# A change to a kernel

A Trainium2 kernel in Tile. Each change is traced through the code before it is run; then its result is given, and at the end why.

## The inputs

From the reference program:

~~~python
D_MODEL = 2048
BATCH = 1
SEQ = 256
DEPTH = 1
DEC_BATCH = 1
DEC_SEQ = 32
PAST_LEN = 128
CHUNK = 64
QBLK = 128
N_MEM = 256
EPS = 1e-6
A_HEADS = 8
A_KV_HEADS = 2
A_HEAD_DIM = 128
A_WIDTH = A_HEADS * A_HEAD_DIM
A_KV_WIDTH = A_KV_HEADS * A_HEAD_DIM
IDX_HEADS = 16
IDX_DIM = 64
TOPK_MAX = 256
IDX_SCALE = (IDX_DIM * IDX_HEADS) ** -0.5
B_WIDTH = 2048
B_HEAD_DIM = 64
B_HEADS = B_WIDTH // B_HEAD_DIM
B_GROUPS = 4
B_HPG = B_HEADS // B_GROUPS
B_STATE = 128
B_CONV = 4
B_CONV_DIM = B_WIDTH + 2 * B_GROUPS * B_STATE
M_HEADS = 4
M_HEAD_DIM = 256
M_WIDTH = M_HEADS * M_HEAD_DIM
N_BRANCH = 3
IN_SPLITS = (A_WIDTH, A_KV_WIDTH, A_KV_WIDTH, IDX_HEADS * IDX_DIM, IDX_DIM, IDX_HEADS, A_WIDTH,
             B_WIDTH, B_CONV_DIM, B_HEADS, M_WIDTH, M_WIDTH, N_BRANCH * D_MODEL)
IN_COLS = sum(IN_SPLITS)
kernel_name = 'dsa_ssd_gated_parallel_streaming_step'
_first_inputs = setup_inputs
_narrow_inputs = setup_inputs
~~~

The reference program's inputs, by name, type and shape:

~~~text
x_prompt: float32 [1, 256, 2048]
x_sample: float32 [1, 32, 2048]
mem_prompt: float32 [1, 256, 2048]
cache_attn_k: float32 [1, 1, 128, 2, 128]
cache_attn_v: float32 [1, 1, 128, 2, 128]
cache_idx_k: float32 [1, 1, 128, 64]
state_conv: float32 [1, 1, 3, 3072]
state_ssm: float32 [1, 1, 32, 64, 128]
cache_mem_k: float32 [1, 1, 256, 4, 256]
cache_mem_v: float32 [1, 1, 256, 4, 256]
norm_in: float32 [1, 2048]
w_in: float32 [1, 2048, 17008]
conv_w: float32 [1, 4, 3072]
conv_b: float32 [1, 3072]
dt_bias: float32 [1, 32]
a_log: float32 [1, 32]
d_skip: float32 [1, 32]
ssm_norm: float32 [1, 2048]
norm_mem: float32 [1, 2048]
w_mem_kv: float32 [1, 2048, 2048]
w_pa: float32 [1, 1024, 2048]
w_pb: float32 [1, 2048, 2048]
w_pm: float32 [1, 1024, 2048]
w_o: float32 [1, 2048, 2048]
norm_final: float32 [2048]
~~~

## The kernel

This version passes the check below. Parts that the changes do not touch are left out, as marked.

~~~python
from contextlib import ExitStack
import concourse.bass as bass
import concourse.tile as tile
from concourse import mybir
from concourse._compat import with_exitstack
F32 = mybir.dt.float32
F32R = mybir.dt.float32r
AF = mybir.ActivationFunctionType
OP = mybir.AluOpType
AX = mybir.AxisListType
P = 128
TP = 256
TS = 32
T = TP + TS
EPS = 1e-6
NEG = -1e30
NOADM = -3e38
SENT = -3.4e38
FMAX = 3.4028234663852886e38
COLS = ((0, 128, 128), (128, 256, 128), (256, 288, 32))
N_MQ, N_IQ, N_AK, N_AV, N_AQ, N_MZ, N_XBC, N_G = 8, 8, 2, 2, 8, 8, 24, 16
class Names:
    pass
@with_exitstack
def step_kernel(ctx, tc, ins, outs):
    nc = tc.nc
    V, S, G, PE = nc.vector, nc.scalar, nc.gpsimd, nc.tensor
    PS = bass.MemoryType.PSUM
    const = ctx.enter_context(tc.tile_pool(name="const", bufs=1))
    wpool = ctx.enter_context(tc.tile_pool(name="wpool", bufs=3))
    big = ctx.enter_context(tc.tile_pool(name="big", bufs=1))
    tmp = ctx.enter_context(tc.tile_pool(name="tmp", bufs=6))
    evp = ctx.enter_context(tc.tile_pool(name="evp", bufs=4))
    stp = ctx.enter_context(tc.tile_pool(name="stp", bufs=12))
    psum = ctx.enter_context(tc.tile_pool(name="psum", bufs=3, space=PS))
    dram = ctx.enter_context(tc.tile_pool(name="dram", bufs=1, space=bass.MemoryType.DRAM))
    ctx.enter_context(tc.manual_schedule())
    def ps():
        return psum.tile([P, 512], F32, tag="ps", bufs=3, name="ps")
    def sd():
        return psum.tile([P, 512], F32, tag="sd", bufs=5, name="sd")
    def t2(n=512):
        return tmp.tile([P, n], F32, tag="t2", name="t2")
    def ev(n=T):
        return evp.tile([P, n], F32, tag="ev", name="ev")
    def st(n=8):
        return stp.tile([P, n], F32, tag="st", name="st")
    SHIFT = {"A": 160, "B": 32, "E": 224, "F": 32}
    def slot(tag, shape, dt=F32):
        o = SHIFT.get(tag, 0) // 4
        n = {"E": 2304, "F": 2304, "G": 2304, "H": 2304}.get(tag, 4608)
        t = big.tile([P, n + o], dt, tag=tag, name=tag)
        m = 1
        for d in shape[1:]:
            m *= d
        t = t[:, o:o + m]
        return t if len(shape) == 2 else t.rearrange("p (a b) -> p a b", a=shape[1])
    def mm(out, lhsT, rhs, start=True, stop=True):
        PE.matmul(out, lhsT, rhs, start=start, stop=stop)
    N = Names()
# ... lines 61 to 64 left out
    def high():
        return const.tile([P, 4616], F32R, name="xh", tag="xh")[:, 0:4608].rearrange("p (k t) -> p k t", k=16)
    xh = high()
    xl = const.tile([P, 16, T], F32R, name="xl", tag="xl")
    X = (xh, xl)
    S.preload_act_table_set("natural_log_exp_and_others")
    g_mem = const.tile([P, 16], F32, name="g_mem")
    S.dma_start(g_mem, ins["cols"][:, 0:16])
    nc.sync.dma_start(N.memraw[:, 0:1], ins["memT"][:, 0:1])
    cols = const.tile([P, 288], F32, name="cols")
# ... lines 75 to 78 left out
    eps = const.tile([P, 1], F32, name="eps")
    V.memset(eps, EPS)
    ones = const.tile([P, P], F32, name="ones")
    G.memset(ones, 1.0)
    ident = const.tile([P, P], F32, name="ident")
    warm = sd()
    for _ in range(10):
        mm(warm[:, 0:P], ones, ones)
    G.affine_select(ident, ones, pattern=[[1, P]], compare_op=OP.is_equal, fill=0.0, base=0,
                    channel_multiplier=-1)
    tri = const.tile([P, P], F32, name="tri")
    G.affine_select(tri, ones, pattern=[[1, P]], compare_op=OP.is_ge, fill=0.0, base=0,
                    channel_multiplier=-1)
    def rsqrt(v, p, n, size):
        r, u = t2(n), t2(n)
        S.activation(r, p, AF.Ln, scale=1.0 / size, bias=eps)
        V.tensor_scalar(v, p, 1.0 / size, EPS, OP.mult, OP.add)
        S.activation(r, r, AF.Exp, scale=-0.5)
        V.scalar_tensor_tensor(u, r, -0.5, r, OP.mult, OP.mult)
        V.tensor_tensor(u, u, v, OP.mult)
        V.scalar_tensor_tensor(v, u, 1.5, r, OP.add, OP.mult)
    def sumsq(acc, src, first, eng=G):
        if first:
            eng.tensor_tensor(acc, src, src, OP.mult)
        else:
            q = ev(acc.shape[1])
            eng.tensor_tensor(q, src, src, OP.mult)
            eng.tensor_tensor(acc, acc, q, OP.add)
    def split_hi(dst, k, src):
        S.activation(dst[0][:, k], src, AF.Copy)
    def split_lo(dst, k, src):
        V.tensor_tensor(dst[1][:, k], src, dst[0][:, k].bitcast(F32), OP.subtract)
    jobs = []
    conv = []
    state = {"c": 0}
    EVEN_ODD = (0, 2, 4, 6, 1, 3, 5, 7)
# ... lines 115 to 143 left out
    def mv_block(c, evac, get):
        box = {}
        for j in range(8):
            def go(wh, wl, j=j):
# ... lines 148 to 158 left out
                if j == 7:
                    evac(box["p"])
            jobs.append((ins["w_mv"][c, j], [P, 2, 512], go))
    def hook(f):
        jobs.append((None, None, f))
    def convert():
        i = state["c"]
        if i >= len(jobs):
            return
        state["c"] += 1
        ap, shape, go = jobs[i]
        if ap is None:
            if shape == "now":
                go()
            else:
                conv.append((None, None, go))
            return convert()
        raw = wpool.tile(shape, F32, tag="wr", name="wr")
        nc.sync.dma_start(raw, ap)
        wh = wpool.tile([P, 1088], F32R, tag="wh", name="wh")
        wl = wpool.tile([P, 1088], F32R, tag="wl", name="wl")
        if shape == [P, 8, P]:
            wh, wl = (bass.AP(tensor=w.tensor, offset=w.offset, ap=[w.ap[0], [544, 2], [P, 4], [1, P]])
                      for w in (wh, wl))
            raw = raw.rearrange("p (k e) c -> p e k c", e=2)
        elif len(shape) == 3:
            wh, wl = (w[:, 0:shape[1] * shape[2]].rearrange("p (a b) -> p a b", b=shape[2]) for w in (wh, wl))
        else:
            wh, wl = (w[:, 0:shape[1] * shape[2] * shape[3]].rearrange("p (a b c) -> p a b c", a=shape[1], b=shape[2])
                      for w in (wh, wl))
        S.activation(wh, raw, AF.Copy)
        V.tensor_tensor(wl, raw, wh.bitcast(F32), OP.subtract)
        conv.append((wh, wl, go))
    queue, active = [], []
    width = {"n": 2}
    def side(*gens):
        queue.extend(gens)
    chains = []
    clock = {"t": 0}
    def turn(key, gap):
        while clock["t"] < clock.get(key, 0):
            yield
        clock[key] = clock["t"] + gap
    def later(*fs):
        chains.append(list(fs))
    def step():
        clock["t"] += 1
# ... lines 206 to 217 left out
        while queue and len(active) < width["n"]:
            g = queue.pop(0)
            try:
                active.append([g, (next(g) or 1) - 1])
            except StopIteration:
                pass
    done = {}
    def mark(n):
        done[n] = done.get(n, 0) + 1
    def need(n, k=1):
        while done.get(n, 0) < k:
            yield
    def drain():
        while queue or active or chains:
            step()
    def run():
        while conv:
            wh, wl, go = conv.pop(0)
            if wh is None:
                go()
                continue
            convert()
            go(wh, wl)
            step()
    N.mkT = slot("E", [P, 8, 256])
    N.mv = slot("F", [P, 2, 1024])
    N.mr = evp.tile([P, 258], F32, tag="ya", bufs=2, name="mr")
    N.xr = evp.tile([P, T], F32, tag="ya", bufs=2, name="xr")
    def mem_load(k0, n, eng=None):
        (eng or nc.sync).dma_start(N.memraw[:, k0:k0 + n], ins["memT"][:, k0:k0 + n])
    def mem_split(k0, n):
        for k in range(k0, k0 + n):
            g = g_mem[:, k:k + 1]
            S.activation(N.memh[:, k], N.memraw[:, k], AF.Copy, scale=g)
            V.scalar_tensor_tensor(N.meml[:, k], N.memraw[:, k], g, N.memh[:, k].bitcast(F32),
                                   OP.mult, OP.subtract)
    def mem_squares():
        yield 2
        N.macc = t2()
        for i in range(8):
            m = N.memraw[:, 2 * i:2 * i + 2].rearrange("p k t -> p (k t)")
            q = N.macc if i == 0 else t2()
            S.activation(q, m, AF.Square)
            if i:
                V.tensor_tensor(N.macc, N.macc, q, OP.add)
            yield
        V.tensor_tensor(N.macc[:, 0:256], N.macc[:, 0:256], N.macc[:, 256:512], OP.add)
        mark("macc")
    def mem_rstd():
        assert done["macc"]
        p = sd()
        mm(p[:, 0:256], ones, N.macc[:, 0:256])
        for m in range(2):
            mm(p[:, 256 + m:257 + m], N.macc[:, m * P:m * P + P], ones[:, 0:1])
        rsqrt(N.mr, p[:, 0:258], 258, 2048)
    def ev_mk(s):
        def f(p):
            if s < 6:
                S.activation(N.mkT[:, s], p, AF.Copy)
                if s == 5:
                    mem_rstd()
                return
            if s == 6:
                for a in (0, 3):
                    V.tensor_tensor(N.mkT[:, a:a + 3], N.mkT[:, a:a + 3],
                                    N.mr[:, None, 0:256].to_broadcast([P, 3, 256]), OP.mult)
            V.tensor_tensor(N.mkT[:, s], p, N.mr[:, 0:256], OP.mult)
            if s == 7:
                G.dma_start(outs["mem_k"], N.mkT)
        return f
    def mk_rows(k0, nk, box):
        def go(wh, wl):
            if k0 == 0:
                box["p"] = [sd()[:, 0:256] for _ in range(4)]
            for n, (w, m) in enumerate(((wh, N.memh), (wh, N.meml), (wl, N.memh))):
                for i in range(nk):
                    for s in range(4):
                        mm(box["p"][s], w[:, i, P * s:P * s + P], m[:, k0 + i], k0 == 0 and n == 0 and i == 0,
                           k0 + nk == 16 and n == 2 and i == nk - 1)
            if k0 + nk == 16:
                for s in range(4):
                    ev_mk(s)(box["p"][s])
        jobs.append((ins["w_mk0"][k0:k0 + nk].rearrange("k p c -> p k c"), [P, nk, 512], go))
    def ev_mv(c):
        def f(pp):
            for m in range(2):
                S.activation(N.mv[:, m, 512 * c:512 * c + 512], pp[m], AF.Copy, scale=N.mr[:, 256 + m:257 + m])
            G.dma_start(outs["mem_v"][:, :, 512 * c:512 * c + 512], N.mv[:, :, 512 * c:512 * c + 512])
        return f
    def x_load(k):
        nc.sync.dma_start(N.x[:, k:k + 2], ins["xT"][:, k:k + 2])
    def x_norm():
        yield 10
        acc = ev()
        for k in range(16):
            q = acc if k == 0 else ev()
            S.activation(q, N.x[:, k], AF.Square)
            if k:
                V.tensor_tensor(acc, acc, q, OP.add)
            if k % 3 == 2:
                yield
# ... lines 319 to 329 left out
    ROWS = ((0, 1), (1, 1), (2, 2), (4, 2), (6, 2), (8, 2), (10, 2), (12, 2), (14, 2))
    box, small = {}, []
    for k0, nk in ROWS:
        if k0 >= 4:
            jobs.append((None, "now", lambda k0=k0, nk=nk: (mem_load(k0, nk), mem_split(k0, nk))))
        mk_rows(k0, nk, box)
    jobs.append((None, "now", lambda: small[0]()))
    for s in range(4, 8):
        for h in range(2):
            jobs.append((None, "now", lambda k=4 * s + 2 * h - 16: x_load(k)))
        strip([ins["w_mk"][s - 4, h] for h in range(2)], (N.memh, N.meml), ev_mk(s), 256)
    for c in range(2):
# ... lines 342 to 350 left out
    dts = const.tile([P, 64], F32, name="dts")
    dtb, alog = dts[:, 0:32], dts[:, 32:64]
    def small_loads():
        nc.sync.dma_start(cols[:, 16:272], ins["cols"][:, 16:272])
        nc.sync.dma_start(dts, bass.AP(tensor=ins["dts"].tensor, offset=ins["dts"].offset, ap=[[0, P], [1, 64]]))
    small.append(small_loads)
    sel = const.tile([P, P], F32, name="sel")
    side(mem_squares(), x_norm())
    wi = {"s": 0}
    def proj(n_, evac):
        for j in range(n_):
            s = wi["s"]
            wi["s"] += 1
            strip([ins["w_in"][s, h] for h in range(2)], X, lambda p, j=j: evac(j, p))
    off = {"o": 0}
    def cut(w, d=None):
        o = off["o"]
        off["o"] += w
        a = N.am[:, o:o + w]
        return a if d is None else a.rearrange("p (a b) -> p a b", a=d)
    def begin_x():
        drain()
        assert done["x"]
        for c in range(1, 4):
            V.tensor_tensor(sel[:, 0:32], ident[:, 0:32] if c == 1 else sel[:, 0:32],
                            ident[:, 32 * c:32 * c + 32], OP.add)
        for c in range(1, 4):
            V.tensor_copy(sel[:, 32 * c:32 * c + 32], sel[:, 0:32])
# ... lines 379 to 394 left out
    def softmax(p, c, width_, scale):
# ... lines 396 to 399 left out
        for i in range(c):
            a = slice(i * width_, (i + 1) * width_)
            S.activation(e[:, a], p[:, a], AF.Exp, scale=scale, bias=m[:, 2 + i:3 + i],
                         accum_out=m[:, 4 + i:5 + i])
        V.reciprocal(m[:, 6:6 + c], m[:, 4:4 + c])
        for i in range(c):
            a = slice(i * width_, (i + 1) * width_)
            V.tensor_scalar(e[:, a], e[:, a], m[:, 6 + i:7 + i], None, OP.mult)
        return e
    def m_head(h):
        p = sd()
# ... lines 411 to 418 left out
        for k in range(2):
            for i in range(2):
                PE.transpose(q[:, k * 256 + i * P:k * 256 + i * P + P],
                             e[:, i * 256 + k * P:i * 256 + k * P + P], ident)
        yield
        pt = t2()
# ... lines 425 to 435 left out
    def m_sample():
# ... lines 437 to 444 left out
        for k in range(2):
            PE.transpose(q[:, k * P:k * P + P], e[:, k * P:k * P + P], ident)
        yield
        pt = t2()[:, 0:256]
# ... lines 449 to 452 left out
            for h in range(4):
                a = k * P + 32 * h
                mm(o[32 * h:32 * h + 32], pt[:, a:a + 32], N.cmv[:, k, 256 * h:256 * h + 256], k == 0, k == 1)
        yield
        u = t2()[:, 0:256]
        S.activation(u, o, AF.Copy)
        yield
        q = sd()[:, 0:256]
        for d in range(2):
            PE.transpose(q[:, d * P:d * P + P], u[:, d * P:d * P + P], ident)
        yield
        S.activation(N.OTm[:, :, TP:T].rearrange("p (h d) t -> p d h t", d=2),
                     q.rearrange("p (d h t) -> p d h t", d=2, h=4), AF.Copy)
        mark("m")
    def begin_m():
        N.OTm = slot("H", [P, 8, T])
        N.mi = t2(3 * P)
        side(*[m_head(h) for h in range(4)], m_sample())
    hook(begin_m)
    wt = const.tile([P, 3, 64], F32, name="wt")
    ws = const.tile([P, 4], F32, name="ws")
    def misc(j, p):
        S.activation(N.IK[0:64, 0:TP], p[0:64, 0:TP], AF.Copy)
        S.activation(N.IK[0:64, 384:416], p[0:64, TP:T], AF.Copy)
        S.activation(N.mi[64:128, 0:TP], p[64:128, 0:TP], AF.Copy)
        S.activation(N.mi[64:128, TP:TP + P].rearrange("p (a b) -> p a b", a=4),
                     p[64:128, None, TP:T].to_broadcast([64, 4, 32]), AF.Copy)
        G.dma_start(N.IK[64:128, 0:TP], N.IK[0:64, 0:TP])
        G.dma_start(N.IK[64:128, 384:416], N.IK[0:64, 384:416])
        G.dma_start(outs["idx_k"][:, 0:TP], N.IK[0:64, 0:TP])
        G.dma_start(outs["idx_k"][:, TP:T], N.IK[0:64, 384:416])
        side(g_misc())
    dt = const.tile([P, 96], F32, name="dt")
    cum = const.tile([P, 96], F32, name="cum")
    ecE = const.tile([P, 96], F32, name="ecE")
    dde = const.tile([P, 96], F32, name="dde")
    scr = dram.tile([32, T], F32, name="scr")
    def g_misc():
        yield
        p = sd()
        for i in range(3):
            PE.transpose(p[:, 64 * i:64 * i + 64], N.mi[64:128, P * i:P * i + P], ident[64:128, 64:128])
        yield
        S.activation(wt, p[:, 0:192].rearrange("p (i c) -> p i c", i=3), AF.Copy)
        yield
        u, e, z, q, a = (t2(96) for _ in range(5))
        v3 = lambda t: t.rearrange("p (i h) -> p i h", i=3)
        V.tensor_tensor(v3(u), wt[:, :, 32:64], dtb[:, None, :].to_broadcast([P, 3, 32]), OP.add)
        V.tensor_scalar(wt[:, :, 0:16], wt[:, :, 0:16], 1.0 / 32, None, OP.mult)
        for c in range(4):
            V.tensor_copy(ws[32 * c:32 * c + 32], wt[32 * c:32 * c + 32, 2, c:16:4])
        mark("misc")
        V.scalar_tensor_tensor(e, u, -1.0, u, OP.mult, OP.max)
        S.activation(e, e, AF.Exp, scale=-1.0)
        S.activation(a[:, 0:32], alog, AF.Exp)
        yield
        V.tensor_scalar(z, e, 2.0, None, OP.add)
        V.reciprocal(z, z)
        V.tensor_tensor(z, z, e, OP.mult)
        V.tensor_tensor(q, z, z, OP.mult)
        V.tensor_scalar(e, q, 1.0 / 17, None, OP.mult)
        for n in (15, 13, 11, 9, 7, 5, 3):
            V.scalar_tensor_tensor(e, e, 1.0 / n, q, OP.add, OP.mult)
        yield
        V.scalar_tensor_tensor(e, e, 1.0, z, OP.add, OP.mult)
        V.tensor_scalar(u, u, 0.0, None, OP.max)
        V.scalar_tensor_tensor(dt, e, 2.0, u, OP.mult, OP.add)
        V.scalar_tensor_tensor(v3(u), v3(dt), -1.0, a[:, None, 0:32].to_broadcast([P, 3, 32]),
                               OP.mult, OP.mult)
        yield
        p = sd()
        for i, (c0, c1, n) in enumerate(COLS):
            h = slice(32 * i, 32 * i + 32)
            mm(p[0:n, h], tri[0:n, 0:n], u[0:n, h])
            mm(p[:, 96 + 32 * i:128 + 32 * i], ones[0:n], u[0:n, h])
        yield
        V.tensor_copy(cum[:, 0:64], p[:, 0:64])
        V.tensor_copy(cum[0:32, 64:96], p[0:32, 64:96])
        V.tensor_tensor(dde[:, 0:64], p[:, 96:160], cum[:, 0:64], OP.subtract)
        V.tensor_tensor(dde[0:32, 64:96], p[0:32, 160:192], cum[0:32, 64:96], OP.subtract)
        S.activation(ecE, p[:, 96:192], AF.Exp)
        S.activation(dde[:, 0:64], dde[:, 0:64], AF.Exp)
        S.activation(dde[0:32, 64:96], dde[0:32, 64:96], AF.Exp)
        yield
        p = sd()
        for i, (c0, c1, n) in enumerate(COLS):
            PE.transpose(p[0:32, c0:c1], cum[0:n, 32 * i:32 * i + 32], ident[0:n, 0:n])
        yield
        cumT = t2(T)[0:32]
        V.tensor_copy(cumT, p[0:32, 0:T])
        G.dma_start(scr, cumT)
    proj(1, misc)
    def begin_a():
        ia = slot("B", [P, 16, T])
        N.iqT, N.aqT = ia[:, 0:8], ia[:, 8:16]
    hook(begin_a)
    def score(j):
        yield from need("misc")
        ps_ = [sd(), sd()]
        for q, k in ((0, 128), (128, 256)):
            for e in range(2):
                a = slice(64 * e, 64 * e + 64)
                mm(ps_[e][:, q:q + k], N.iqT[a, j, q:q + 128], N.IK[a, 0:k])
        yield
        for e in range(2):
            h = 2 * j + e
            r = t2()[:, 0:384]
            S.activation(r, ps_[e][:, 0:384], AF.Relu)
            for i, a in enumerate((slice(0, 128), slice(128, 384))):
                w = wt[:, i, h:h + 1]
                if h == 0:
                    V.tensor_scalar(N.acc[:, a], r[:, a], w, None, OP.mult)
                else:
                    V.scalar_tensor_tensor(N.acc[:, a], r[:, a], w, N.acc[:, a], OP.mult, OP.add)
        mark("score")
    def score_sample():
        yield from need("score", 8)
        pp = []
        for b in range(2):
            p = sd()
            pp.append(p)
            for r in range(2):
                for c in range(4):
                    h = 4 * (2 * b + r) + c
                    a = slice(64 * (h % 2), 64 * (h % 2) + 64)
                    mm(p[32 * c:32 * c + 32, 160 * r:160 * r + 160], N.iqT[a, h // 2, TP:T], N.IK[a, 256:416])
        yield
        s = N.acc[:, 384:544]
        for b in range(2):
            r_ = t2()[:, 0:320]
            S.activation(r_, pp[b][:, 0:320], AF.Relu)
            for r in range(2):
                w = ws[:, 2 * b + r:2 * b + r + 1]
                q = r_[:, 160 * r:160 * r + 160]
                if b == 0 and r == 0:
                    V.tensor_scalar(N.work[:, 0:160], q, w, None, OP.mult)
                else:
                    V.scalar_tensor_tensor(N.work[:, 0:160], q, w, N.work[:, 0:160], OP.mult, OP.add)
        yield
        p = sd()
# ... lines 593 to 596 left out
    def select():
# ... lines 598 to 600 left out
        for r in range(8):
            for i, a in enumerate((slice(0, 128), slice(128, 384), slice(384, 544))):
                if i == 2 and r >= 5:
                    continue
                src = N.acc if r == 0 else N.work
                m8 = st()
                V.max(m8, src[:, a])
                V.match_replace(N.work[:, a], m8, src[:, a], SENT)
            yield
        V.tensor_scalar(N.bias, N.work, SENT, NEG, OP.not_equal, OP.mult)
        V.tensor_scalar(N.work, N.acc, -1.0, None, OP.mult)
        V.tensor_tensor(N.work, N.work, N.acc, OP.max)
        V.tensor_scalar(N.work, N.work, FMAX, NEG, OP.is_gt, OP.mult)
        V.tensor_tensor(N.bias, N.bias, N.work, OP.add)
        for c in (64, 320):
            V.memset(N.bias[0:64, c:c + 64], NEG)
        mark("select")
    def ev_iq(j, p):
        S.activation(N.iqT[:, j], p, AF.Copy)
        side(score(j))
        if j == 7:
            side(score_sample(), select())
    proj(N_IQ, ev_iq)
    def ev_ak(j, p):
        S.activation(N.aKT[:, j], p, AF.Copy)
        V.tensor_copy(N.KS[:, j, 128:160], p[:, TP:T])
        if j == 1:
            G.dma_start(outs["attn_k"], N.aKT)
    def g_av():
        yield
        p, q = sd(), sd()
        for i, (c0, c1, n) in enumerate(COLS):
            for j in range(2):
                o = p[:, 256 * i + P * j:256 * i + P * j + P] if i < 2 else q[0:32, P * j:P * j + P]
                PE.transpose(o, N.aVT[:, j, c0:c1], ident)
        yield
        S.activation(N.VP, p.rearrange("p (i c) -> p i c", i=2), AF.Copy)
        V.tensor_copy(N.Vn[0:32], q[0:32, 0:256])
        mark("select")
    def ev_av(j, p):
        S.activation(N.aVT[:, j], p, AF.Copy)
        if j == 1:
            G.dma_start(outs["attn_v"], N.aVT)
            side(g_av())
# ... lines 645 to 647 left out
    def ev_mz(j, p):
        assert done["m"] == 5
        if j == 0:
            N.ym = (slot("E", [P, 8, T], F32R), slot("F", [P, 8, T], F32R))
        g = ev()
        S.activation(g, p, AF.Silu)
        V.tensor_tensor(g, g, N.OTm[:, j], OP.mult)
        later(lambda: split_hi(N.ym, j, g), lambda: split_lo(N.ym, j, g))
        if j == 4:
            width["n"] = 4
            side(*[a_head(h) for h in range(8)], a_sample(0), a_sample(1))
    proj(N_MZ, ev_mz)
    ASC = 128 ** -0.5
    KEYS = (slice(0, 128), slice(128, 384))
    def a_head(h):
# ... lines 663 to 669 left out
        s = t2()[:, 0:384]
        V.scalar_tensor_tensor(s, p[:, 0:384], ASC, N.bias[:, 0:384], OP.mult, OP.add)
        m = st()
        for i, a in enumerate(KEYS):
            V.tensor_reduce(m[:, i:i + 1], s[:, a], AX.X, OP.max, negate=True)
            S.activation(s[:, a], s[:, a], AF.Exp, bias=m[:, i:i + 1], accum_out=m[:, 2 + i:3 + i])
        yield
        V.reciprocal(m[:, 4:6], m[:, 2:4])
        for i, a in enumerate(KEYS):
            V.tensor_scalar(s[:, a], s[:, a], m[:, 4 + i:5 + i], None, OP.mult)
        yield 2
        q = sd()
        for i in range(3):
            PE.transpose(q[:, P * i:P * i + P], s[:, P * i:P * i + P], ident)
        yield
        pt = t2()[:, 0:384]
        S.activation(pt, q[:, 0:384], AF.Copy)
        yield 2
        o = sd()
        c = slice(P * kv, P * kv + P)
        mm(o[:, 0:128], N.VP[:, 0, c], pt[:, 0:128])
        mm(o[:, 128:256], N.VP[:, 0, c], pt[:, 128:256], True, False)
# ... lines 692 to 695 left out
    def a_sample(kv):
# ... lines 697 to 702 left out
        s = t2()[:, 0:160]
        V.scalar_tensor_tensor(s, p, ASC, N.bias[:, 384:544], OP.mult, OP.add)
        m = st()
        V.tensor_reduce(m[:, 0:1], s, AX.X, OP.max, negate=True)
        S.activation(s, s, AF.Exp, bias=m[:, 0:1], accum_out=m[:, 1:2])
        yield
        V.reciprocal(m[:, 2:3], m[:, 1:2])
        V.tensor_scalar(s, s, m[:, 2:3], None, OP.mult)
        yield 2
        q = sd()
        PE.transpose(q[:, 0:128], s[:, 0:128], ident)
        PE.transpose(q[0:32, 128:256], s[:, 128:160], ident)
        yield
        pt = t2()[:, 0:256]
# ... lines 717 to 719 left out
        o = sd()[:, 0:128]
        c = slice(P * kv, P * kv + P)
        mm(o, N.Vc[:, c], pt[:, 0:128], True, False)
        mm(o, N.Vn[0:32, c], pt[0:32, 128:256], False, True)
# ... lines 724 to 726 left out
    cso = const.tile([P, 24, 6], F32, name="cso")
    order = list(range(4)) + list(range(16, 24)) + list(range(4, 16))
    def begin_xbc():
        N.OTa = slot("H", [P, 8, T])
        mark("OTa")
        N.xs = slot("D", [P, 16, T])
        N.bc = slot("G", [P, 8, T])
    def ev_xbc(n, p):
# ... lines 735 to 739 left out
        S.activation(u[:, 262:294], p[:, TP:T], AF.Copy)
        G.tensor_copy(cso[:, c, 0:3], u[:, 256:259])
        G.tensor_copy(cso[:, c, 3:6], u[:, 291:294])
        y = t2(296)
        V.tensor_scalar(y[:, 0:291], u[:, 0:291], cw[:, c, 0:1], cbias[:, c:c + 1], OP.mult, OP.add)
        for i in (1, 2):
            V.scalar_tensor_tensor(y[:, 0:291], u[:, i:i + 291], cw[:, c, i:i + 1], y[:, 0:291], OP.mult, OP.add)
        d = N.xs[:, c] if c < 16 else N.bc[:, c - 16]
        for a, b, m in ((0, 0, TP), (TP, 259, TS)):
            V.scalar_tensor_tensor(d[:, a:a + m], u[:, b + 3:b + 3 + m], cw[:, c, 3:4], y[:, b:b + m],
                                   OP.mult, OP.add)
        if n % 4 == 3:
            d = N.xs[:, c - 3:c + 1] if c < 16 else N.bc[:, c - 19:c - 15]
            later(lambda: S.activation(d, d, AF.Silu))
        if n == 23:
            G.dma_start(outs["conv"], cso)
    hook(begin_xbc)
    proj(N_XBC, ev_xbc)
    def begin_scan():
        drain()
        N.hh = slot("A", [P, 2, 2048])
        G.dma_start(N.hh[:, 1], ins["state_ssm"])
        xd = slot("B", [P, 4608])
        N.Lt = xd[:, 0:8 * T].rearrange("p (h t) -> p h t", h=8)
        N.xdt = xd[:, 8 * T:8 * T + 1536].rearrange("p (i c) -> p i c", i=3)
        N.ecB = xd[:, 8 * T + 1536:8 * T + 1536 + 640].rearrange("p (j t) -> p j t", j=4)
        N.merged = slot("C", [P, 16, T])
        width["n"] = 1
        side(*[scan(g) for g in range(4)])
    def heads(a):
        return a.rearrange("p (h c) -> p h c", h=8)
    def scan(g):
        hs = slice(512 * g, 512 * g + 512)
        Lt, xdt, ecB, hh, xs = N.Lt, N.xdt, N.ecB, N.hh, N.xs
        B_, C_ = N.bc[:, g], N.bc[:, 4 + g]
        src = scr[0:1]
        def col(t, i, n):
            c = 32 * i + 8 * g
            return t[0:n, c:c + 8, None].to_broadcast([n, 8, 64])
        G.dma_start(Lt, bass.AP(tensor=src.tensor, offset=src.offset + 8 * g * T,
                                ap=[[0, P], [T, 8], [1, T]]))
        for e in range(2):
            G.dma_start(ecB[64 * e:64 * e + 64],
                        bass.AP(tensor=src.tensor, offset=src.offset + (8 * g + e) * T + P,
                                ap=[[0, 64], [2 * T, 4], [1, 160]]))
        pc, pb = sd(), sd()
        for i, (c0, c1, n) in enumerate(COLS):
            mm(pc[0:n, c0:c1], B_[:, c0:c1], C_[:, c0:c1])
        for i, (c0, c1, n) in enumerate(COLS):
            PE.transpose(pb[0:n, P * i:P * i + P], B_[:, c0:c1], ident)
        yield
        cbm, bt = t2(T), t2(384)
        V.tensor_tensor(cbm[:, 0:256].rearrange("p (i t) -> p i t", i=2),
                        pc[:, 0:256].rearrange("p (i t) -> p i t", i=2),
                        tri[:, None, :].to_broadcast([P, 2, P]), OP.mult)
        V.tensor_tensor(cbm[0:32, 256:288], pc[0:32, 256:288], tri[0:32, 0:32], OP.mult)
        S.activation(bt[:, 0:256], pb[:, 0:256], AF.Copy)
        S.activation(bt[0:32, 256:384], pb[0:32, 256:384], AF.Copy)
        yield
        px = []
        for i, (c0, c1, n) in enumerate(COLS):
            p = sd()
            px.append(p)
            for j in range(4):
                PE.transpose(p[0:n, P * j:P * j + P], xs[:, 4 * g + j, c0:c1], ident)
        yield
        def xd(i):
            n = COLS[i][2]
            V.tensor_tensor(heads(xdt[0:n, i]), heads(px[i][0:n]), col(dt, i, n), OP.mult)
        def ddx(i):
            n = COLS[i][2]
            d = t2()
            G.tensor_tensor(heads(d[0:n]), heads(xdt[0:n, i]), col(dde, i, n), OP.mult)
            return d
        def decay(*rs):
            for r in rs:
                for i, (c0, c1, n) in enumerate(COLS):
                    h = 32 * i + 8 * g + r
                    V.tensor_scalar(Lt[0:n, r, c0:c1], Lt[0:n, r, c0:c1], cum[0:n, h:h + 1], 0.0,
                                    OP.subtract, OP.min)
        def mask(eng, r0, r1):
            eng.tensor_tensor(Lt[:, r0:r1, 0:256], Lt[:, r0:r1, 0:256],
                              cbm[:, None, 0:256].to_broadcast([P, r1 - r0, 256]), OP.mult)
        xd(0)
        xd(1)
        yield
        xd(2)
        d = ddx(0)
        decay(0, 1)
        yield
        decay(2, 3)
        S.activation(ecB, ecB, AF.Exp)
        p = sd()
        mm(p, bt[:, 0:128], d)
        yield
        decay(4, 5)
        S.activation(Lt[:, 0:4, 0:256], Lt[:, 0:4, 0:256], AF.Exp)
        S.activation(hh[:, 0, hs], p, AF.Copy)
        yield
        decay(6, 7)
        mask(G, 0, 2)
        yield
        S.activation(Lt[:, 4:8, 0:256], Lt[:, 4:8, 0:256], AF.Exp)
        S.activation(Lt[0:32, :, 256:288], Lt[0:32, :, 256:288], AF.Exp)
        mask(V, 2, 4)
        yield
        mask(V, 4, 6)
        mask(G, 6, 8)
        G.tensor_tensor(Lt[0:32, :, 256:288], Lt[0:32, :, 256:288],
                        cbm[0:32, None, 256:288].to_broadcast([32, 8, 32]), OP.mult)
        yield 2
        po = []
        def out(*js):
            for j in js:
                po.append(sd())
            for j in js:
                for i, (c0, c1, n) in enumerate(COLS[0:2]):
                    for e in range(2):
                        r = 2 * j + e
                        mm(po[j][64 * e:64 * e + 64, c0:c1], xdt[:, i, 64 * r:64 * r + 64], Lt[:, r, c0:c1])
                for w, o, c0, c1 in ((0, 288, 128, 256), (1, 416, 256, 288)):
                    for e in range(2):
                        a = P * (4 * g + j) + 64 * e
                        mm(po[j][64 * e:64 * e + 64, o:o + c1 - c0], hh[:, w, a:a + 64], C_[:, c0:c1])
            for j in js:
                for e in range(2):
                    r = 2 * j + e
                    mm(po[j][64 * e:64 * e + 64, 256:288], xdt[0:32, 2, 64 * r:64 * r + 64], Lt[0:32, r, 256:288])
        def put(j):
            p, s = po[j], 4 * g + j
            V.scalar_tensor_tensor(xs[:, s], xs[:, s], d_col[:, s:s + 1], p[:, 0:T], OP.mult, OP.add)
            y = ev()[:, 0:160]
            V.tensor_tensor(y, p[:, 288:448], ecB[:, j], OP.mult)
            G.tensor_tensor(xs[:, s, 128:288], xs[:, s, 128:288], y, OP.add)
        out(0, 1)
        yield
        put(0)
        put(1)
        ds = [ddx(1), ddx(2)]
        out(2, 3)
        yield
        put(2)
        put(3)
        pp = []
        for i, n in ((1, 128), (2, 32)):
            p = sd()
            mm(p, bt[0:n, P * i:P * i + P], ds[i - 1][0:n])
            pp.append(p)
        for i, w in ((1, 0), (2, 1)):
            G.tensor_tensor(heads(hh[:, w, hs]), heads(hh[:, w, hs]), col(ecE, i, P), OP.mult)
        yield
        for w in range(2):
            V.tensor_tensor(hh[:, w, hs], hh[:, w, hs], pp[w], OP.add)
        G.dma_start(outs["ssm"][:, :, hs], hh[:, :, hs])
    hook(begin_scan)
    proj(N_G, lambda j, p: S.activation(N.merged[:, j], p, AF.Sigmoid))
    def ev_pm(j):
        def f(p):
            V.tensor_tensor(N.merged[:, j], N.merged[:, j], p, OP.mult)
        return f
    for j in range(16):
        strip([ins["w_pm"][j]], "ym", ev_pm(j))
    def ev_az(j, p):
        if j == 0:
            N.ya = (slot("E", [P, 8, T], F32R), slot("F", [P, 8, T], F32R))
        g = ev()
        S.activation(g, p, AF.Silu)
        V.tensor_tensor(g, g, N.OTa[:, j], OP.mult)
        later(lambda: split_hi(N.ya, j, g), lambda: split_lo(N.ya, j, g))
    proj(8, ev_az)
    def begin_y():
        drain()
        width["n"] = 2
        N.yb = (slot("A", [P, 16, T], F32R), slot("B", [P, 16, T], F32R))
    def y_norm(g, acc):
        xs = N.xs
        yield 2
        p = sd()
        mm(p[:, 0:T], ones, acc)
        yield
        v = ev()
        rsqrt(v, p[:, 0:T], T, 512)
        yield
        for s in range(4 * g, 4 * g + 4):
            V.scalar_tensor_tensor(xs[:, s], xs[:, s], g_ssm[:, s:s + 1], v, OP.mult, OP.mult)
            later(lambda s=s: split_hi(N.yb, s, xs[:, s]), lambda s=s: split_lo(N.yb, s, xs[:, s]))
            yield
    def ev_bz(j, p):
        xs = N.xs
        g = ev()
        S.activation(g, p, AF.Silu)
        G.tensor_tensor(xs[:, j], xs[:, j], g, OP.mult)
        if j % 4 == 0:
            N.yacc = evp.tile([P, T], F32, tag="ya", bufs=2, name="ya")
        sumsq(N.yacc, xs[:, j], j % 4 == 0)
        if j % 4 == 3:
            side(y_norm(j // 4, N.yacc))
    hook(begin_y)
    proj(16, ev_bz)
    def ev_ga(j, p):
        if j == 0:
            N.sa = [slot("G", [P, 8, T]), slot("H", [P, 8, T])]
        S.activation(N.sa[j // 8][:, j % 8], p, AF.Sigmoid)
    proj(N_G, ev_ga)
    def ev_pa(j):
        def f(p):
            a = N.sa[j // 8][:, j % 8]
            V.tensor_tensor(a, a, p, OP.mult)
            G.tensor_tensor(N.merged[:, j], N.merged[:, j], a, OP.add)
        return f
    for j in range(16):
        strip([ins["w_pa"][j]], "ya", ev_pa(j))
    def ev_gb(j, p):
        if j == 0:
            drain()
            N.sb = slot("D", [P, 16, T])
        S.activation(N.sb[:, j], p, AF.Sigmoid)
    proj(N_G, ev_gb)
    def begin_pb():
        N.mg = (high(),
                const.tile([P, 16, T], F32R, name="mgl", tag="xl"))
    def ev_pb(j):
        def f(p):
            m = N.merged[:, j]
            V.tensor_tensor(N.sb[:, j], N.sb[:, j], p, OP.mult)
            V.tensor_tensor(m, m, N.sb[:, j], OP.add)
            if j < 15:
                later(lambda: split_hi(N.mg, j, m), lambda: split_lo(N.mg, j, m))
            else:
                split_hi(N.mg, j, m)
                split_lo(N.mg, j, m)
        return f
    hook(begin_pb)
    for j in range(16):
        strip([ins["w_pb"][j, h] for h in range(2)], "yb", ev_pb(j))
    GROUPS = ((0, 4), (4, 8), (8, 12), (12, 15), (15, 16))
    def begin_o():
        S.preload_act_table_set("natural_log_exp_and_others")
        N.x2 = slot("A", [P, 16, T])
        N.facc = evp.tile([P, T], F32, tag="ya", bufs=2, name="ya")
        N.res = [slot("G", [P, 8, T]), slot("H", [P, 8, T])]
        for i in range(2):
            G.dma_start(N.res[i], ins["xT"][:, 8 * i:8 * i + 8])
    def ev_o(j):
        def f(p):
            V.tensor_tensor(N.x2[:, j], p, N.res[j // 8][:, j % 8], OP.add)
            if j < 15:
                sumsq(N.facc, N.x2[:, j], j == 0)
                G.tensor_scalar(N.x2[:, j], N.x2[:, j], g_fin[:, j:j + 1], None, OP.mult)
                return
            q, v, x2 = ev(), ev(), N.x2
            V.tensor_tensor(q, x2[:, j], x2[:, j], OP.mult)
# ... lines 992 to 995 left out
            rsqrt(v, p[:, 0:T], T, 2048)
            for n, (a, b) in enumerate(GROUPS):
                V.tensor_tensor(x2[:, a:b], x2[:, a:b], v[:, None].to_broadcast([P, b - a, T]), OP.mult)
                (nc.sync if n % 2 else S).dma_start(outs["y"][:, a:b], x2[:, a:b])
        return f
    hook(begin_o)
    for j in range(16):
        strip([ins["w_o"][j, h] for h in range(2)], "mg", ev_o(j))
    run()
_COLS = {}
# ... lines 1006 to 1011 left out
def kernel(**inputs):
# ... lines 1013 to 1016 left out
    def strips(w):
        k, n = w.shape
        return w.reshape(k // 1024, 8, P, n // P, P).transpose(3, 0, 2, 1, 4)
    def chan(t):
        return t.reshape(t.shape[0], -1, P).transpose(2, 1, 0)
    def col(v):
        return v.reshape(-1, P).T
    w_in = a["w_in"][0]
    def c(n):
        return w_in[:, _COLS[n][0]:_COLS[n][1]]
    xbc = c("b_xbc")
    order = [c("m_q"), c("i_k"), c("i_w"), np.zeros((2048, 16), np.float32), c("b_dt"), c("i_q"),
# ... lines 1029 to 1031 left out
    lay = {
# ... lines 1033 to 1042 left out
        "cols": np.concatenate([
            col(a["norm_mem"][0]), col(a["norm_in"][0]), col(a["ssm_norm"][0]), col(a["norm_final"]),
            col(np.repeat(a["d_skip"][0], 64)),
            a["conv_w"][0].reshape(4, 24, P).transpose(2, 1, 0).reshape(P, 96), col(a["conv_b"][0]),
            a["state_conv"][0, 0].reshape(3, 24, P).transpose(2, 1, 0).reshape(P, 72)], 1),
        "dts": np.concatenate([a["dt_bias"][0], a["a_log"][0]]),
# ... lines 1049 to 1061 left out
    for n, v in lay.items():
        v = np.ascontiguousarray(v)
        arrays["in_" + n] = v
        ia[n] = nc.dram_tensor("in_" + n, v.shape, mybir.dt.from_np(v.dtype), kind="ExternalInput").ap()
    for n, s in outs.items():
        oa[n] = nc.dram_tensor("out_" + n, s, F32, kind="ExternalOutput").ap()
# ... lines 1068 to 1071 left out
    def tok(t):
        return t.transpose(2, 1, 0).reshape(t.shape[2], -1)
    y = tok(o["y"])
    ak = tok(o["attn_k"]).reshape(T, 2, P)
    av = tok(o["attn_v"]).reshape(T, 2, P)
    ik = o["idx_k"].T
    cv = o["conv"].transpose(2, 1, 0).reshape(6, 3072)
    hs = o["ssm"].transpose(1, 2, 0).reshape(2, 32, 64, P)
    mk = tok(o["mem_k"]).reshape(256, 4, 256)
    mv = o["mem_v"].transpose(1, 0, 2).reshape(256, 4, 256)
    got = (y[None, :TP], y[None, TP:], ak[None, None, :TP], av[None, None, :TP], ik[None, None, :TP],
           cv[None, None, 0:3], hs[None, None, 0], mk[None, None], mv[None, None],
           ak[None, None, TP:], av[None, None, TP:], ik[None, None, TP:], cv[None, None, 3:6],
           hs[None, None, 1])
    return tuple(np.ascontiguousarray(t) for t in got)
~~~

## The check

Each version is built for the chip and then run in the instruction-level simulator with its race detector on. The run must end, and the outputs must be finite and agree with the reference within bounds. A version can fail by a data race, a semaphore race, a deadlock, NaN or inf, wrong values, a read of memory that it has not written, or a refusal by the build. The simulator fills memory that was never written with NaN and refuses most reads of bytes that still belong to an earlier tile. Tile gives a tile its slot at its first write; tiles of one tag take their slots in the order in which the code first writes them, while other ready work may be reordered; a deadlock over slots is found when the kernel is built. The race detector takes semaphore waits and drains, with what follows from them, as order. Queue order serves between TensorE's matmuls and transposes, except in the row-tile case below; on another engine it does not order a compute instruction's write after an earlier compute instruction's read, whatever the distance. It also counts as data races, when nothing orders them, two engines on one PSUM bank and 32-partition quadrant, reads included; two matmuls from different row tiles of one tiling mode into one bank and quadrant; and two Pool instructions in which different Q7 cores both read or both write the same 16 partitions, the cores being counted from each operand's start partition. A wait on an engine's compute instruction covers its earlier compute instructions. Most reads of SBUF or PSUM bytes last written under another tensor's name are refused, padding included.

## Change 1, to the kernel above

~~~diff
--- before.py
+++ after.py
@@ -486,6 +486,8 @@
     cum = const.tile([P, 96], F32, name="cum")
     ecE = const.tile([P, 96], F32, name="ecE")
     dde = const.tile([P, 96], F32, name="dde")
+    smp = const.tile([P, 3, 8], F32, name="smp")
+    tri4 = const.tile([P, 32], F32, name="tri4")
     scr = dram.tile([32, T], F32, name="scr")
     def g_misc():
         yield
@@ -523,16 +525,20 @@
         p = sd()
         for i, (c0, c1, n) in enumerate(COLS):
             h = slice(32 * i, 32 * i + 32)
-            mm(p[0:n, h], tri[0:n, 0:n], u[0:n, h])
+            for a in range(0, P, n):
+                mm(p[a:a + n, h], tri[0:n, 0:n], u[0:n, h])
             mm(p[:, 96 + 32 * i:128 + 32 * i], ones[0:n], u[0:n, h])
         yield
-        V.tensor_copy(cum[:, 0:64], p[:, 0:64])
-        V.tensor_copy(cum[0:32, 64:96], p[0:32, 64:96])
-        V.tensor_tensor(dde[:, 0:64], p[:, 96:160], cum[:, 0:64], OP.subtract)
-        V.tensor_tensor(dde[0:32, 64:96], p[0:32, 160:192], cum[0:32, 64:96], OP.subtract)
+        V.tensor_copy(cum, p[:, 0:96])
+        V.tensor_tensor(dde, p[:, 96:192], cum, OP.subtract)
         S.activation(ecE, p[:, 96:192], AF.Exp)
-        S.activation(dde[:, 0:64], dde[:, 0:64], AF.Exp)
-        S.activation(dde[0:32, 64:96], dde[0:32, 64:96], AF.Exp)
+        S.activation(dde, dde, AF.Exp)
+        for j in range(4):
+            a = slice(32 * j, 32 * j + 32)
+            for i, t in enumerate((dt, cum, dde)):
+                G.tensor_copy(smp[a, i].rearrange("p (g e) -> p g e", g=4),
+                              t[a, 64:96].rearrange("p (g r) -> p g r", g=4)[:, :, 2 * j:2 * j + 2])
+            G.tensor_copy(tri4[a], tri[a, a])
         yield
         p = sd()
         for i, (c0, c1, n) in enumerate(COLS):
@@ -773,50 +779,67 @@
         Lt, xdt, ecB, hh, xs = N.Lt, N.xdt, N.ecB, N.hh, N.xs
         B_, C_ = N.bc[:, g], N.bc[:, 4 + g]
         src = scr[0:1]
+        Ls, xds = Lt[:, 0:2, 256:288], xdt[:, 2, 0:P]
+        def two(a):
+            return a.rearrange("p (e c) -> p e c", e=2)
+        def scol(i, w):
+            return smp[:, i, 2 * g:2 * g + 2, None].to_broadcast([P, 2, w])
         def col(t, i, n):
             c = 32 * i + 8 * g
             return t[0:n, c:c + 8, None].to_broadcast([n, 8, 64])
-        G.dma_start(Lt, bass.AP(tensor=src.tensor, offset=src.offset + 8 * g * T,
-                                ap=[[0, P], [T, 8], [1, T]]))
+        G.dma_start(Lt[:, :, 0:256], bass.AP(tensor=src.tensor, offset=src.offset + 8 * g * T,
+                                             ap=[[0, P], [T, 8], [1, 256]]))
+        for j in range(4):
+            G.dma_start(Ls[32 * j:32 * j + 32], bass.AP(tensor=src.tensor, offset=src.offset + (8 * g + 2 * j) * T + 256,
+                                                        ap=[[0, 32], [T, 2], [1, 32]]))
         for e in range(2):
             G.dma_start(ecB[64 * e:64 * e + 64],
                         bass.AP(tensor=src.tensor, offset=src.offset + (8 * g + e) * T + P,
                                 ap=[[0, 64], [2 * T, 4], [1, 160]]))
         pc, pb = sd(), sd()
-        for i, (c0, c1, n) in enumerate(COLS):
-            mm(pc[0:n, c0:c1], B_[:, c0:c1], C_[:, c0:c1])
-        for i, (c0, c1, n) in enumerate(COLS):
-            PE.transpose(pb[0:n, P * i:P * i + P], B_[:, c0:c1], ident)
+        for i, (c0, c1, n) in enumerate(COLS[0:2]):
+            mm(pc[:, c0:c1], B_[:, c0:c1], C_[:, c0:c1])
+        for i, (c0, c1, n) in enumerate(COLS[0:2]):
+            PE.transpose(pb[:, P * i:P * i + P], B_[:, c0:c1], ident)
+        for a in range(0, P, 32):
+            mm(pc[a:a + 32, 256:288], B_[:, 256:288], C_[:, 256:288])
+        for a in range(0, P, 32):
+            mm(pb[a:a + 32, 256:384], B_[:, 256:288], ident)
         yield
         cbm, bt = t2(T), t2(384)
         V.tensor_tensor(cbm[:, 0:256].rearrange("p (i t) -> p i t", i=2),
                         pc[:, 0:256].rearrange("p (i t) -> p i t", i=2),
                         tri[:, None, :].to_broadcast([P, 2, P]), OP.mult)
-        V.tensor_tensor(cbm[0:32, 256:288], pc[0:32, 256:288], tri[0:32, 0:32], OP.mult)
-        S.activation(bt[:, 0:256], pb[:, 0:256], AF.Copy)
-        S.activation(bt[0:32, 256:384], pb[0:32, 256:384], AF.Copy)
+        V.tensor_tensor(cbm[:, 256:288], pc[:, 256:288], tri4, OP.mult)
+        S.activation(bt, pb[:, 0:384], AF.Copy)
         yield
         px = []
         for i, (c0, c1, n) in enumerate(COLS):
             p = sd()
             px.append(p)
             for j in range(4):
-                PE.transpose(p[0:n, P * j:P * j + P], xs[:, 4 * g + j, c0:c1], ident)
+                if n == P:
+                    PE.transpose(p[:, P * j:P * j + P], xs[:, 4 * g + j, c0:c1], ident)
+                else:
+                    mm(p[32 * j:32 * j + 32, 0:P], xs[:, 4 * g + j, c0:c1], ident)
         yield
         def xd(i):
-            n = COLS[i][2]
-            V.tensor_tensor(heads(xdt[0:n, i]), heads(px[i][0:n]), col(dt, i, n), OP.mult)
+            if i == 2:
+                V.tensor_tensor(two(xds), two(px[2][:, 0:P]), scol(0, 64), OP.mult)
+            else:
+                V.tensor_tensor(heads(xdt[:, i]), heads(px[i]), col(dt, i, P), OP.mult)
         def ddx(i):
-            n = COLS[i][2]
             d = t2()
-            G.tensor_tensor(heads(d[0:n]), heads(xdt[0:n, i]), col(dde, i, n), OP.mult)
+            if i == 2:
+                G.tensor_tensor(two(d[:, 0:P]), two(xds), scol(2, 64), OP.mult)
+            else:
+                G.tensor_tensor(heads(d), heads(xdt[:, i]), col(dde, i, P), OP.mult)
             return d
         def decay(*rs):
             for r in rs:
-                for i, (c0, c1, n) in enumerate(COLS):
+                for i, (c0, c1, n) in enumerate(COLS[0:2]):
                     h = 32 * i + 8 * g + r
-                    V.tensor_scalar(Lt[0:n, r, c0:c1], Lt[0:n, r, c0:c1], cum[0:n, h:h + 1], 0.0,
-                                    OP.subtract, OP.min)
+                    V.tensor_scalar(Lt[:, r, c0:c1], Lt[:, r, c0:c1], cum[:, h:h + 1], 0.0, OP.subtract, OP.min)
         def mask(eng, r0, r1):
             eng.tensor_tensor(Lt[:, r0:r1, 0:256], Lt[:, r0:r1, 0:256],
                               cbm[:, None, 0:256].to_broadcast([P, r1 - r0, 256]), OP.mult)
@@ -837,16 +860,17 @@
         S.activation(hh[:, 0, hs], p, AF.Copy)
         yield
         decay(6, 7)
+        for e in range(2):
+            V.tensor_scalar(Ls[:, e], Ls[:, e], smp[:, 1, 2 * g + e:2 * g + e + 1], 0.0, OP.subtract, OP.min)
         mask(G, 0, 2)
         yield
         S.activation(Lt[:, 4:8, 0:256], Lt[:, 4:8, 0:256], AF.Exp)
-        S.activation(Lt[0:32, :, 256:288], Lt[0:32, :, 256:288], AF.Exp)
+        S.activation(Ls, Ls, AF.Exp)
         mask(V, 2, 4)
         yield
         mask(V, 4, 6)
         mask(G, 6, 8)
-        G.tensor_tensor(Lt[0:32, :, 256:288], Lt[0:32, :, 256:288],
-                        cbm[0:32, None, 256:288].to_broadcast([32, 8, 32]), OP.mult)
+        G.tensor_tensor(Ls, Ls, cbm[:, None, 256:288].to_broadcast([P, 2, 32]), OP.mult)
         yield 2
         po = []
         def out(*js):
@@ -863,8 +887,8 @@
                         mm(po[j][64 * e:64 * e + 64, o:o + c1 - c0], hh[:, w, a:a + 64], C_[:, c0:c1])
             for j in js:
                 for e in range(2):
-                    r = 2 * j + e
-                    mm(po[j][64 * e:64 * e + 64, 256:288], xdt[0:32, 2, 64 * r:64 * r + 64], Lt[0:32, r, 256:288])
+                    a = slice(32 * j, 32 * j + 32)
+                    mm(po[j][64 * e:64 * e + 64, 256:288], xds[a, 64 * e:64 * e + 64], Ls[a, e])
         def put(j):
             p, s = po[j], 4 * g + j
             V.scalar_tensor_tensor(xs[:, s], xs[:, s], d_col[:, s:s + 1], p[:, 0:T], OP.mult, OP.add)
@@ -880,16 +904,18 @@
         yield
         put(2)
         put(3)
-        pp = []
-        for i, n in ((1, 128), (2, 32)):
-            p = sd()
-            mm(p, bt[0:n, P * i:P * i + P], ds[i - 1][0:n])
-            pp.append(p)
+        pp = [sd(), sd(), sd()]
+        mm(pp[0], bt[:, P:2 * P], ds[0])
+        for j in range(4):
+            a = slice(32 * j, 32 * j + 32)
+            mm(pp[1 + j % 2][:, P * (j // 2):P * (j // 2) + P], bt[a, 2 * P:3 * P], ds[1][a, 0:P])
         for i, w in ((1, 0), (2, 1)):
             G.tensor_tensor(heads(hh[:, w, hs]), heads(hh[:, w, hs]), col(ecE, i, P), OP.mult)
         yield
-        for w in range(2):
-            V.tensor_tensor(hh[:, w, hs], hh[:, w, hs], pp[w], OP.add)
+        V.tensor_tensor(hh[:, 0, hs], hh[:, 0, hs], pp[0], OP.add)
+        h1 = hh[:, 1, hs].rearrange("p (a b c) -> p a b c", a=2, b=2)
+        for b in range(2):
+            V.tensor_tensor(h1[:, :, b], h1[:, :, b], pp[1 + b][:, 0:256].rearrange("p (a c) -> p a c", a=2), OP.add)
         G.dma_start(outs["ssm"][:, :, hs], hh[:, :, hs])
     hook(begin_scan)
     proj(N_G, lambda j, p: S.activation(N.merged[:, j], p, AF.Sigmoid))
~~~

### Trace

1. The hunks in order.
- New const tiles `smp` [P,3,8] and `tri4` [P,32], 96 and 128 bytes per partition.
- `g_misc`: the `tri` matmul is repeated over partition blocks; `cum` and `dde` become full [P,96]; GpSimd copies fill `smp` and `tri4`.
- `scan`: views `Ls = Lt[:, 0:2, 256:288]` and `xds = xdt[:, 2, 0:P]`; the `Lt` DMA is cut to 256 columns, and four DMAs fill `Ls`; `pc` and `pb` sample parts are written on four quadrants.
- `cbm`, `bt` full width; `px[2]` by four matmuls; `xd`, `ddx`, `decay` reshaped.
- `Ls` decay, Exp and mask.
- `out`: the last loop reads `xds[a]`, `Ls[a, e]` at partitions 32j.
- State update: three `sd` tiles; four matmuls from partitions 32j into `pp[1]`, `pp[2]`; strided adds into `hh[:, 1, hs]`.

2. `g_misc` matmuls. For i = 0, 1, n = 128 and `range(0, P, n)` gives a = 0 only. For i = 2, a = 0, 32, 64, 96: `tri[0:32, 0:32]` times `u[0:32, 64:96]` into `p[a:a+32, 64:96]`. The operands start at partition 0 every time, so this is one row tile and four column tiles on four quadrants. Each matmul is a single group, so its start flag clears bits and no pending sum. `p[:, 0:192]` is now written on all 128 partitions before `V.tensor_copy(cum, p[:, 0:96])`. VectorE and ScalarE both read that bank, and Tile serialises two engines on one bank within a tile.

3. Are the sources of `smp` written? `dt` is written whole by `V.scalar_tensor_tensor(dt, e, 2.0, u, ...)`. Its columns 64:96 come from `N.mi[64:128, TP:TP + P]`, which `misc` fills with the 32 sample tokens repeated four times, so partition 32j+t holds token t. `cum` and `dde` have the same repetition after step 2. Column 8g+r, with r = 2j+e, lands at `smp[32j+t, i, 2g+e]`. For j = 3, g = 3, e = 1 that is head 31, column 95, into column 7. `scol` and the `Ls` decay read columns 2g+e, which matches.

4. The Pool copies. In each copy, input and output start at the same partition 32j, so cores 0 and 1 of the instruction serve the same 16 partitions on both sides. Copies for different j touch different quadrants. `tri4[a]` takes `tri[a, a]`, the diagonal block, which equals `tri[0:32, 0:32]` since the pattern depends on column minus partition. `tri` was written from start partition 0, so its writer cores differ from these readers for j > 0; that is a read after a write, for which Tile emits the wait. The later Pool read `scol(2, 64)` in `ddx(2)` is likewise a read after write. No earlier Pool instruction reads `dt`, `cum` or `dde`; the later Pool read `col(dde, i, P)` covers columns 0:64 from partition 0, and `dde[a, 64:96]` was read from partition 32j. Different cores thus read the same partitions, but many ordered steps lie between: `xdt` depends on `Lt`-slot and `scr` work. This stays a possible fault, not a certain one.

5. DMAs. `scr` is [32, 288]. For g = 3, j = 3 the offset is (24+6)·288+256, with rows 30 and 31 and columns 256:288, so the last element is 31·288+287, inside the tensor. `Ls` is written on all 128 partitions for rows 0:2. Rows 2:8 of columns 256:288 are no longer written, and no remaining line reads them: `mask` and the Exp calls stop at column 256.

6. `pc`, `pb`, `px[2]`. `mm(pb[a:a+32, 256:384], B_[:, 256:288], ident)` has K = 128, M = 32, N = 128 and gives the transposed B block on each quadrant. `bt` reads `pb[:, 0:384]`, all written. `px[2][32j:32j+32, 0:P]` holds strip 4g+j, heads 2j and 2j+1, and `xd(2)` reads only columns 0:128. All these matmuls use rows from partition 0, so queue order serves. `cbm[:, 256:288]` takes one PSUM and one SBUF input, both from partition 0.

7. `out`, last loop. For js = (0, 1): j = 0 uses rows 0:32 into `po[0]`, j = 1 rows 32:64 into `po[1]`. Are two row tiles on one bank? Each j has its own live tile, hence its own bank. Within one j both e share the row tile, and they write quadrants 0-1 and 2-3. The earlier writes to `po[j]` have K = 128, another tiling mode. For js = (2, 3) the rows are 64:96 and 96:128, again into separate tiles. A reused slot passes through the reads in `put`, which order it. Values: `xds[32j+t, 64e+c]` against `Ls[32j+t, e]` reproduces head 2j+e.

8. The state update loop, run by hand with K = 32, M = 128, N = 128.
- j = 0: rows 0:32, into `pp[1][:, 0:128]`.
- j = 1: rows 32:64, into `pp[2][:, 0:128]`.
- j = 2: rows 64:96, into `pp[1][:, 128:256]`.
- j = 3: rows 96:128, into `pp[2][:, 128:256]`.
`pp[1]` is one 2 KiB bank, and both j = 0 and j = 2 write all four quadrants of it. They come from row tiles 0 and 2 of the same 32-row tiling mode. `pp[2]` takes row tiles 1 and 3 in the same way.

9. Does anything order j = 0 before j = 2? The four matmuls are issued back to back with no `yield` and no other engine's instruction between them. Their inputs `bt` and `ds[1]` are ready before the first, so no wait involves completion of j = 0. Their columns are disjoint, and Tile gives two TensorE instructions in one bank queue order only. The Trainium skill, page "PSUM — Partial Sum Buffer", states that different row tiles cannot access one bank at the same time, that software must synchronise them, and that disjoint columns do not avoid the collision. The Trainium skill, page "TensorE: Matmul & The Clock Gate", says row-tiled matmuls start a few nanoseconds apart and run concurrently, so the one matmul in between does not separate them. The check counts this pair as a data race, first at g = 0.

10. Remaining places. `h1` splits 512 columns as a·256+b·128+c, so strip j = 2a+b matches `pp[1 + j % 2]` at column block j // 2, and the values would agree. The `sd` tag has five slots; `pp` takes three after `put(2)` and `put(3)` are written, which free `po`, and `scan` runs at width 1, so no slot cycle follows from the printed lines. `strip` and `step` are partly left out, and their PSUM use is not assumed. SBUF grows by 224 bytes per partition; the total cannot be formed.

11. Weighing. The indices, written regions and values hold in steps 2 to 7 and 10. The Pool read pairing of step 4 is only possible and would be of the same kind. The pair in steps 8 and 9 occurs on every schedule: row tiles 0 and 2 write the bank of `pp[1]`, and row tiles 1 and 3 the bank of `pp[2]`, with queue order alone between them. The build should succeed, and the run is expected to stop on a PSUM bank conflict in the first `scan`.

Verdict before the run: it fails with a data race (chance of passing: 14 in 100).

### Result

The version failed with a data race.

~~~text
PsumBankConflict: PSUM bank conflict (core 0): PE WRITE(sd_6535) and the earlier PE WRITE(sd_6535) both use PSUM bank 0, partitions 0-31, and nothing orders them: the earlier instruction is PE instruction #4139 and engine PE is only synchronized with PE instructions through #4093. PSUM collision: two Tensor Engine matmuls from different row tiles (stationary operands at SBUF partitions 0 and 64, tiling mode 32x128) write the same PSUM bank quadrant (partitions 0-127 and 0-127) without ordering. The PE array runs different row tiles of one tiling mode concurrently; on trn2 this is NRT error 1004 (PSUM_COLLISION) at 4 or more fp32 columns per matmul and silently wrong sums at 1-2 columns.
Prior Instruction I-6538 :  PE Matmult wait:S[Pool_49]>=123 out=[dt.float32@sd_6535_set:[[512, 128], [1, 128]]] in=[dt.float32@t2_6471_set:[[512, 32], [1, 128]], dt.float32@t2_6044_set+256:[[384, 32], [1, 128]]] start_tensor_calc=True stop_tensor_calc=True tile_size=(32, 128) tile_position=(0, 0) 
Current Instruction I-6540 :  PE Matmult out=[dt.float32@sd_6535_set+128:[[512, 128], [1, 128]]] in=[dt.float32@t2_6471_set+32768:[[512, 32], [1, 128]], dt.float32@t2_6044_set+24832:[[384, 32], [1, 128]]] start_tensor_calc=True stop_tensor_calc=True tile_size=(32, 128) tile_position=(64, 0) 
~~~

## Trying a fix

Steps 8 and 9 found this fault. `sd_6535` is `pp[1]`: I-6538 is j = 0 at tile position (0, 0), and I-6540 is j = 2 at (64, 0), column offset 128. A repair needs a separate bank for each of the four row tiles.

~~~diff
--- before.py
+++ after.py
@@ -905,16 +905,16 @@
         put(2)
         put(3)
-        pp = [sd(), sd(), sd()]
+        pp = [sd() for _ in range(5)]
         mm(pp[0], bt[:, P:2 * P], ds[0])
         for j in range(4):
             a = slice(32 * j, 32 * j + 32)
-            mm(pp[1 + j % 2][:, P * (j // 2):P * (j // 2) + P], bt[a, 2 * P:3 * P], ds[1][a, 0:P])
+            mm(pp[1 + j][:, 0:P], bt[a, 2 * P:3 * P], ds[1][a, 0:P])
         for i, w in ((1, 0), (2, 1)):
             G.tensor_tensor(heads(hh[:, w, hs]), heads(hh[:, w, hs]), col(ecE, i, P), OP.mult)
         yield
         V.tensor_tensor(hh[:, 0, hs], hh[:, 0, hs], pp[0], OP.add)
-        h1 = hh[:, 1, hs].rearrange("p (a b c) -> p a b c", a=2, b=2)
-        for b in range(2):
-            V.tensor_tensor(h1[:, :, b], h1[:, :, b], pp[1 + b][:, 0:256].rearrange("p (a c) -> p a c", a=2), OP.add)
+        for j in range(4):
+            h1 = hh[:, 1, 512 * g + P * j:512 * g + P * j + P]
+            V.tensor_tensor(h1, h1, pp[1 + j][:, 0:P], OP.add)
         G.dma_start(outs["ssm"][:, :, hs], hh[:, :, hs])
     hook(begin_scan)
~~~

Each row tile now writes its own live tile, and two live tiles never share a bank. A reused bank is ordered through the reads of its former tile. The five tiles take all five `sd` slots over one `yield`: `po` is read out by then and `scan` runs at width 1, so only a left-out `strip` that takes `sd` could close a cycle; it likely uses `ps`. Later groups and the output values have not been run yet. Chance of passing: 86 in 100.

The patched version passed the check.

The run confirms the patch: the build found no slot cycle with five `sd` tiles held over the `yield`, and later groups and values hold; the patched version was not run on a chip. It cures the fault by separate banks, so the row tiles need no order among themselves; the pairing of strips in `pp[1]` and `pp[2]` is given up, and four adds replace two. That a repair needs four separate banks was too strict: a wait that orders j = 0 before j = 2 and j = 1 before j = 3 would also remove the fault (not tried). That `strip` uses `ps` remains a guess at left-out lines.

## Why change 1 failed

The rule that decides the case stands in the message and in the Trainium skill, page "PSUM — Partial Sum Buffer": different row tiles of one tiling mode may not write one bank and quadrant at once, and software must order them. Before the change the sample matmul ran from partition 0 into a tile of its own. On a chip error 1004 is expected: the page measures it at four or more fp32 columns per matmul, and these write 128 (not run).

The trace in hindsight. Steps 8 and 9 decided it, and the run bore them out: I-6540 prints no wait. Step 4 left the Pool reads of `dde` from different start partitions open on a loose ordering argument; its clause that `xdt` depends on `scr` work has no line behind it, since `xd` forms `xdt` from `px` with `dt` or `smp`. The order lies elsewhere, in the lines as they are written: `cbm[:, 256:288]` on VectorE waits for the Pool copies into `tri4`, the last of which follows all copies from `dde`, and `ddx(0)` waits for `xd(0)`, which stands after `cbm` on VectorE. The patched version keeps those lines, and no race was reported over them. Step 10 left the PSUM use of `strip` and `step` and the SBUF total unformed; the build succeeded, which settles slots and space. The second collision that step 8 named, in `pp[2]`, was not reported by the failing run and is absent from the patched version.

To carry over. When a change spreads small-K matmuls over row tiles, list for each matmul its operand start partition and its PSUM bank. Two different row tiles of one tiling mode writing the same bank and quadrant can collide even at disjoint columns, unless a wait or an explicit drain orders them.
